# Planner rule that lets the SP queue wait for a slot, per-bank eviction inside two SGU v products, and one residual add done by an accumulating DMA

A Trainium2 kernel in Tile, reviewed for correctness before it was run.

## The reference

~~~python
import jax, jax.numpy as jnp
from jax import lax
import numpy as np
D_MODEL = 1024
BATCH = 1
SEQ = 512
DEPTH = 2
N_MIXERS = 3
POOL_WINDOWS = (2, 4, 8, 16)
POOL_GROUPS = len(POOL_WINDOWS)
POOL_GROUP_DIM = D_MODEL // POOL_GROUPS
SGU_CHUNK = 128
SGU_WIDTH = D_MODEL
SGU_HEAD_DIM = 128
SGU_HEADS = SGU_WIDTH // SGU_HEAD_DIM
MLA_HEADS = 16
MLA_Q_LORA = 256
MLA_KV_LORA = 128
MLA_NOPE = 128
MLA_ROPE = 64
MLA_V = 128
ROPE_THETA = 10000.0
Q_BLOCK = 128
D_FF = 4 * D_MODEL
RMS_EPS = 1e-6
LN_EPS = 1e-5
MAX_POS_OFFSET = 4096
N_POOL_LAYERS = len(range(0, DEPTH, N_MIXERS))
N_SGU_LAYERS = len(range(1, DEPTH, N_MIXERS))
N_MLA_LAYERS = len(range(2, DEPTH, N_MIXERS))
kernel_name = 'hybrid_pool_sgu_mla_decoder'
def rmsnorm(x, g):
    xf = x.astype(jnp.float32)
    y = xf * lax.rsqrt(jnp.mean(xf * xf, axis=-1, keepdims=True) + RMS_EPS)
    return (y * g.astype(jnp.float32)).astype(x.dtype)
def layernorm(x, g, b):
    xf = x.astype(jnp.float32)
    mu = jnp.mean(xf, axis=-1, keepdims=True)
    xc = xf - mu
    var = jnp.mean(xc * xc, axis=-1, keepdims=True)
    y = xc * lax.rsqrt(var + LN_EPS)
    return (y * g.astype(jnp.float32) + b.astype(jnp.float32)).astype(x.dtype)
def modulate(h, shift, scale):
    return h * (1.0 + scale[:, None, :]) + shift[:, None, :]
def pool_mixer(h, w, scale):
    B_, S_, _ = h.shape
    hf = h.astype(jnp.float32).reshape(B_, S_, POOL_GROUPS, POOL_GROUP_DIM)
    cs = jnp.cumsum(hf, axis=1)
    cs = jnp.concatenate([jnp.zeros_like(cs[:, :1]), cs], axis=1)
    t = jnp.arange(S_, dtype=jnp.float32)
    outs = []
    for gi, win in enumerate(POOL_WINDOWS):
        csg = cs[:, :, gi]
        upper = csg[:, 1:]
        lower = jnp.concatenate([jnp.zeros_like(csg[:, :win - 1]), csg[:, :S_ - win + 1]], axis=1)
        count = jnp.minimum(t + 1.0, float(win))[None, :, None]
        outs.append((upper - lower) / count - hf[:, :, gi])
    pooled = jnp.stack(outs, axis=2).astype(h.dtype)
    y = jnp.einsum('bsgc,gcd->bsgd', pooled, w).reshape(B_, S_, D_MODEL)
    return y * scale
def sgu_mixer(h, w_in, ln_g, ln_b, w_s, b_s, w_out):
    B_, S_, _ = h.shape
    z = jax.nn.gelu(h @ w_in, approximate=False)
    u, v = jnp.split(z, 2, axis=-1)
    v = layernorm(v, ln_g, ln_b)
    nc = S_ // SGU_CHUNK
    v = v.reshape(B_, nc, SGU_CHUNK, SGU_HEADS, SGU_HEAD_DIM)
    mask = jnp.tril(jnp.ones((SGU_CHUNK, SGU_CHUNK), dtype=bool))
    ws = jnp.where(mask[None], w_s, 0)
    mixed = jnp.einsum('hts,bnshc->bnthc', ws, v) + b_s.T[None, None, :, :, None]
    gated = u * mixed.reshape(B_, S_, SGU_WIDTH)
    return gated @ w_out
def apply_rope(x, cos, sin):
    x1, x2 = jnp.split(x, 2, axis=-1)
    return jnp.concatenate([x1 * cos - x2 * sin, x2 * cos + x1 * sin], axis=-1)
def mla_mixer(h, positions, w_dq_dkv, q_norm_g, kv_norm_g, w_uq, w_ukv, w_o):
    B_, S_, _ = h.shape
    lat = h @ w_dq_dkv
    c_q, c_kv, k_rope = jnp.split(lat, [MLA_Q_LORA, MLA_Q_LORA + MLA_KV_LORA], axis=-1)
    c_q = rmsnorm(c_q, q_norm_g)
    c_kv = rmsnorm(c_kv, kv_norm_g)
    q = (c_q @ w_uq).reshape(B_, S_, MLA_HEADS, MLA_NOPE + MLA_ROPE)
    q_nope, q_rope = jnp.split(q, [MLA_NOPE], axis=-1)
    kv = (c_kv @ w_ukv).reshape(B_, S_, MLA_HEADS, MLA_NOPE + MLA_V)
    k_nope, v = jnp.split(kv, [MLA_NOPE], axis=-1)
    inv_freq = ROPE_THETA ** (-jnp.arange(0, MLA_ROPE, 2, dtype=jnp.float32) / MLA_ROPE)
    ang = positions.astype(jnp.float32)[..., None] * inv_freq
    cos, sin = jnp.cos(ang), jnp.sin(ang)
    q_rope = apply_rope(q_rope.astype(jnp.float32), cos[:, :, None], sin[:, :, None]).astype(h.dtype)
    k_rope = apply_rope(k_rope.astype(jnp.float32), cos, sin).astype(h.dtype)
    sm_scale = (MLA_NOPE + MLA_ROPE) ** -0.5
    nb = S_ // Q_BLOCK
    def to_blocks(t):
        return jnp.moveaxis(t.reshape(B_, nb, Q_BLOCK, *t.shape[2:]), 1, 0)
    k_idx = jnp.arange(S_)
    def attend_block(args):
        qn, qr, blk = args
        s = jnp.einsum('bqhd,bkhd->bhqk', qn, k_nope, preferred_element_type=jnp.float32)
        s = s + jnp.einsum('bqhr,bkr->bhqk', qr, k_rope, preferred_element_type=jnp.float32)
        q_idx = blk * Q_BLOCK + jnp.arange(Q_BLOCK)
        causal = k_idx[None, :] <= q_idx[:, None]
        s = jnp.where(causal[None, None], s * sm_scale, -1e30)
        p = jax.nn.softmax(s, axis=-1).astype(v.dtype)
        return jnp.einsum('bhqk,bkhd->bqhd', p, v)
    out = lax.map(attend_block, (to_blocks(q_nope), to_blocks(q_rope), jnp.arange(nb)))
    out = jnp.moveaxis(out, 0, 1).reshape(B_, S_, MLA_HEADS * MLA_V)
    return out @ w_o
def sq_relu_mlp(h, w1, w2):
    return jnp.square(jax.nn.relu(h @ w1)) @ w2
def setup_inputs(seed: int = 0) -> dict:
    key = jax.random.key(seed)
    ks = jax.random.split(key, 32)
    f32 = jnp.float32
    def nrm(k, shape, std):
        return jax.random.normal(k, shape, f32) * std
    def gain(k, shape):
        return 1.0 + 0.1 * jax.random.normal(k, shape, f32)
    x = jax.random.normal(ks[0], (BATCH, SEQ, D_MODEL), f32)
    c = jax.random.normal(ks[1], (BATCH, D_MODEL), f32)
    offset = jax.random.randint(ks[2], (BATCH, 1), 0, MAX_POS_OFFSET, dtype=jnp.int32)
    positions = (offset + jnp.arange(SEQ, dtype=jnp.int32)[None, :]).astype(jnp.int32)
    return {
        'x': x,
        'c': c,
        'positions': positions,
        'ada_w': nrm(ks[3], (DEPTH, D_MODEL, 6 * D_MODEL), 0.5 * D_MODEL ** -0.5),
        'ada_b': nrm(ks[4], (DEPTH, 6 * D_MODEL), 0.02),
        'norm_mix_g': gain(ks[5], (DEPTH, D_MODEL)),
        'norm_mlp_g': gain(ks[6], (DEPTH, D_MODEL)),
        'pool_w': nrm(ks[7], (N_POOL_LAYERS, POOL_GROUPS, POOL_GROUP_DIM, POOL_GROUP_DIM), POOL_GROUP_DIM ** -0.5),
        'pool_scale': gain(ks[8], (N_POOL_LAYERS, D_MODEL)),
        'sgu_w_in': nrm(ks[9], (N_SGU_LAYERS, D_MODEL, 2 * SGU_WIDTH), D_MODEL ** -0.5),
        'sgu_ln_g': gain(ks[10], (N_SGU_LAYERS, SGU_WIDTH)),
        'sgu_ln_b': nrm(ks[11], (N_SGU_LAYERS, SGU_WIDTH), 0.02),
        'sgu_w_s': nrm(ks[12], (N_SGU_LAYERS, SGU_HEADS, SGU_CHUNK, SGU_CHUNK), SGU_CHUNK ** -0.5),
        'sgu_b_s': gain(ks[13], (N_SGU_LAYERS, SGU_HEADS, SGU_CHUNK)),
        'sgu_w_out': nrm(ks[14], (N_SGU_LAYERS, SGU_WIDTH, D_MODEL), SGU_WIDTH ** -0.5),
        'mla_w_dq_dkv': nrm(ks[15], (N_MLA_LAYERS, D_MODEL, MLA_Q_LORA + MLA_KV_LORA + MLA_ROPE), D_MODEL ** -0.5),
        'mla_q_norm_g': gain(ks[16], (N_MLA_LAYERS, MLA_Q_LORA)),
        'mla_kv_norm_g': gain(ks[17], (N_MLA_LAYERS, MLA_KV_LORA)),
        'mla_w_uq': nrm(ks[18], (N_MLA_LAYERS, MLA_Q_LORA, MLA_HEADS * (MLA_NOPE + MLA_ROPE)), MLA_Q_LORA ** -0.5),
        'mla_w_ukv': nrm(ks[19], (N_MLA_LAYERS, MLA_KV_LORA, MLA_HEADS * (MLA_NOPE + MLA_V)), MLA_KV_LORA ** -0.5),
        'mla_w_o': nrm(ks[20], (N_MLA_LAYERS, MLA_HEADS * MLA_V, D_MODEL), (MLA_HEADS * MLA_V) ** -0.5),
        'mlp_w1': nrm(ks[21], (DEPTH, D_MODEL, D_FF), D_MODEL ** -0.5),
        'mlp_w2': nrm(ks[22], (DEPTH, D_FF, D_MODEL), D_FF ** -0.5),
        'final_g': gain(ks[23], (D_MODEL,)),
    }
def reference(x, c, positions, ada_w, ada_b, norm_mix_g, norm_mlp_g, pool_w, pool_scale,
              sgu_w_in, sgu_ln_g, sgu_ln_b, sgu_w_s, sgu_b_s, sgu_w_out,
              mla_w_dq_dkv, mla_q_norm_g, mla_kv_norm_g, mla_w_uq, mla_w_ukv, mla_w_o,
              mlp_w1, mlp_w2, final_g):
    c_act = jax.nn.silu(c)
    for i in range(DEPTH):
        mod = c_act @ ada_w[i] + ada_b[i]
        sh1, sc1, g1, sh2, sc2, g2 = jnp.split(mod, 6, axis=-1)
        h = modulate(rmsnorm(x, norm_mix_g[i]), sh1, sc1)
        kind, j = i % N_MIXERS, i // N_MIXERS
        if kind == 0:
            y = pool_mixer(h, pool_w[j], pool_scale[j])
        elif kind == 1:
            y = sgu_mixer(h, sgu_w_in[j], sgu_ln_g[j], sgu_ln_b[j], sgu_w_s[j], sgu_b_s[j], sgu_w_out[j])
        else:
            y = mla_mixer(h, positions, mla_w_dq_dkv[j], mla_q_norm_g[j], mla_kv_norm_g[j],
                          mla_w_uq[j], mla_w_ukv[j], mla_w_o[j])
        x = x + g1[:, None, :] * y
        h = modulate(rmsnorm(x, norm_mlp_g[i]), sh2, sc2)
        x = x + g2[:, None, :] * sq_relu_mlp(h, mlp_w1[i], mlp_w2[i])
    return rmsnorm(x, final_g)
_drawn_inputs = setup_inputs
def setup_inputs(seed=0):
    import zlib
    import numpy as np
    out = dict(_drawn_inputs(seed))
    spreads = {}
    factors = {'sgu_ln_g': 4.263, 'sgu_ln_b': 25.86, 'sgu_b_s': 2.839}
    for name, (base, spread) in spreads.items():
        noise = np.random.default_rng([zlib.crc32(name.encode()), seed]).standard_normal(out[name].shape)
        drawn = base * np.exp(spread * noise) if base else spread * noise
        out[name] = __import__('jax').numpy.asarray(drawn.astype(out[name].dtype))
    for name, factor in factors.items():
        out[name] = (out[name] * factor).astype(out[name].dtype)
    return out
~~~

## The kernel before

This version passed the check below.

Parts that the change does not touch are left out, as marked.

~~~python
from contextlib import ExitStack
import concourse.bass as bass
import concourse.tile as tile
from concourse import mybir
from concourse._compat import with_exitstack
F32 = mybir.dt.float32
F32R = mybir.dt.float32r
AF = mybir.ActivationFunctionType
ALU = mybir.AluOpType
PSUM = bass.MemoryType.PSUM
PE = mybir.EngineType.PE
P = 128
D = 1024
S = 512
KD = D // P
NT = S // P
HEADS = 8
RMS_EPS = 1e-6
LN_EPS = 1e-5
SWEEP = 7
LATE = 6
LINE = 128
BASE = 32
V_C, V_ADAB, V_MIX, V_MLP, V_PS, V_LNG, V_LNB, V_N = 0, 8, 104, 120, 136, 144, 152, 160
# ... lines 25 to 30 left out
LOADS = """
# ... lines 32 to 34 left out
WORK = """
# ... lines 36 to 38 left out
    be00 m10 be01 m12 sm00 qm13 qm12 bt30 m23 qm10 be30 qm23 fin1 m20 win1 m21 pd1 m22 qm20 qm21 qm22 win2
    fin2 pr3 g2 bt31 qg2 pr2 pd2 be31 gf2 sm03 sm33 ad2 sm02 sm30 pr5 g3 pr4 qg3 sm32 g4 gf3 sm31 sm01 g5P
    ad3 qg4 bt11 gf4 qg5 ad4 gf5 bt10 sk4 ad5 be10 be11 sm10 sk5V sm12 n00P ss4 sm11V hi0 sm13V ss5 n01P qn00
    s3 n31P qn01 bt21 tot diag nf0 be21 bt20 be20 lo0 qn31
"""
SPIN = 3
EARLY = 2
SPILL = (5, 7)
COLUMNS = (0, 5, 8, 10, 12, 14, 16, 17, 19, 21, 23, 24, 26, 28, 30, 31, 33, 35, 37, 38, 41, 44, 47, 50)
LEAD = dict(SP=0.0, POOL=0.0, ACT=9.0, DVE=9.0, PE=13.0, fresh=7.0, wait=.5, look=16, gap=2.0)
A_PARTS = ((0, 0, 1, 2, 7), (0, 0, 0, 1, 2))
class Plan:
    HOP = 0.08
    QUEUED = 2.5
    SPARE = 3.0
    def __init__(self):
        self.ops, self.on, self.allocs, self.caps, self.fresh = [], False, {}, {}, set()
    def engine(self, real, name, pools=None):
        plan = self
        class Proxy:
            def __getattr__(_, attr):
                f = getattr(real, attr)
                if not callable(f) or attr[0].isupper():
                    return f
                def call(*a, **kw):
                    if not plan.on:
                        return f(*a, **kw)
                    plan.record(name, attr, f, a, kw)
                return call
        return Proxy()
    def pool(self, real, fresh=False):
        plan = self
        class Pool:
            def tile(_, *a, **kw):
                t = real.tile(*a, **kw)
                if plan.on:
                    plan.allocs.setdefault(t.tensor.tag, []).append(t.tensor.name)
                    plan.caps[t.tensor.tag] = t.tensor.bufs or t.tensor.tag_meta.bufs
                    if fresh:
                        plan.fresh.add(t.tensor.tag)
                return t
        return Pool()
    def record(self, name, attr, f, a, kw):
        aps = [x for x in a if hasattr(x, "tensor")]
        out = [kw["out"]] if "out" in kw else aps[:1]
        ins = [x for x in aps if x is not out[0]] + [x for k, x in kw.items() if k not in ("out", "accum_out") and hasattr(x, "tensor")]
        if "accum_out" in kw:
            out.append(kw["accum_out"])
        self.ops.append((name, attr, lambda: f(*a, **kw), out, ins, kw))
    @staticmethod
    def words(ap):
# ... lines 90 to 156 left out
    def run(self, lead):
# ... lines 158 to 160 left out
        N = len(ops)
# ... lines 162 to 186 left out
        for i, o in enumerate(ops):
            if o[0] == "PE":
                at[i] = t
                t += cost[i][0]
        late = [0.0] * N
        for i in range(N - 1, -1, -1):
            rest = 0 if any(tag[x].startswith("hb") for x in self.tiles[i]) else 5
            x = min([late[j] - cost[j][1] for j in succs[i] if j > i], default=t + rest)
            if i in at:
                x = min(x, at[i] + cost[i][1])
            late[i] = x
        left = [len(p) for p in self.preds]
        when = [0.0] * N
        done = [None] * N
        start = [None] * N
        ready = {e: [] for e in ("PE", "DVE", "ACT", "POOL", "SP")}
        pe = [i for i, o in enumerate(ops) if o[0] == "PE"]
        ppos = 0
        opened, nxt, held, togo = set(), {t: 0 for t in order}, {t: len(before[t]) for t in order}, {x: len(u) for x, u in users.items()}
        place = {x: (t, k) for t, a in order.items() for k, x in enumerate(a)}
        def fits(i):
            need = {}
            for x in self.tiles[i]:
                if x in place and x not in opened:
                    t, k = place[x]
                    if t in self.fresh and now < lead["fresh"] or k != nxt[t] + need.get(t, 0) or held[t] + need.get(t, 0) >= caps[t]:
                        return False
                    need[t] = need.get(t, 0) + 1
            return True
        lock = {i for i, o in enumerate(ops) if o[0] == "POOL" and o[1] == "tensor_tensor"}
        gap = {i for i in sorted(lock)[:-NT] if any(ops[j][0] == "DVE" and i in self.preds[j] for j in succs[i])}
        due = set()
        spot = {i: k for k, i in enumerate(pe)}
        sums = [0.0]
        for i in pe:
            sums.append(sums[-1] + cost[i][0])
        last = [max((spot[j] for j in p if j in spot), default=-1) for p in self.preds]
        unstarted = [sum(j not in spot for j in p) for p in self.preds]
        eta = [0.0] * N
        soon = {e: set() for e in ready}
        def seen(j):
            k = last[j]
            return 0.0 if k < ppos else max(free["PE"], now) + sums[k + 1] - sums[ppos] + 0.165
        def yields(e, i):
            end = now + cost[i][0]
            for j in soon[e]:
                if last[j] >= ppos + lead["look"]:
                    continue
                slack = late[j] - cost[j][1]
                at = max(eta[j], seen(j))
                if j != i and at < end + 0.15 and slack < end + lead["wait"] and late[i] - cost[i][1] > max(slack, at) + cost[j][0] and fits(j):
                    return True
            return False
        for j in range(N):
            if not unstarted[j] and last[j] >= 0:
                soon[ops[j][0]].add(j)
        events, now, free = [], 0.0, {e: lead[e] for e in ready}
        lines, moved_to, epoch = {e: [] for e in ready}, 0.0, 0
        def flow(t):
# ... lines 246 to 250 left out
        def landing():
# ... lines 252 to 255 left out
            if ends:
                w, e = min(ends)
                heapq.heappush(events, (max(now, now + w), -2, epoch, e))
        for e in (*ready, "fresh"):
            heapq.heappush(events, (lead[e], -1))
        for i in range(N):
            if any(ap.space == PSUM and ap.tensor.name not in place for ap in ops[i][3] + ops[i][4]):
                when[i] = lead["PE"]
            if not left[i] and ops[i][0] != "PE":
                heapq.heappush(ready[ops[i][0]], (late[i], i))
        count = 0
        while count < N:
            moved = True
            while moved:
                moved = False
                for e in ready:
                    if e == "DVE" and any(i in gap and when[i] <= now + 1e-9 and k - cost[i][1] < now + lead["gap"] for k, i in ready["POOL"]):
                        continue
                    if free[e] > now + 1e-9 or e == "SP" and sum(x[0] for x in lines[e]) > self.QUEUED or len(lines[e]) > 6:
                        continue
                    if e == "PE":
                        pick = pe[ppos] if ppos < len(pe) and not left[pe[ppos]] and when[pe[ppos]] <= now + 1e-9 and fits(pe[ppos]) else None
                    else:
                        pick, back = None, []
                        while ready[e]:
                            k, i = heapq.heappop(ready[e])
                            if e == "DVE" and due and i not in due:
                                back.append((k, i))
                                continue
                            if when[i] <= now + 1e-9 and fits(i) and not (e in ("DVE", "ACT") and not due and yields(e, i)) and not (i in lock and free["DVE"] > now + 1e-9):
                                pick = i
                                break
                            back.append((k, i))
                        for x in back:
                            heapq.heappush(ready[e], x)
                    if pick is None:
                        continue
                    i = pick
                    if e == "PE":
                        ppos += 1
                    for x in self.tiles[i]:
                        if x in place and x not in opened:
                            t, _ = place[x]
                            opened.add(x)
                            nxt[t] += 1
                            held[t] += 1
                    start[i] = now
                    if ops[i][1] == "dma_start":
                        issue = 0.85 if e == "POOL" else 0.35
                        free[e] = now + issue
                        flow(now)
                        row = min(x.free_size() for x in (*ops[i][3], *ops[i][4]))
                        lines[e].append([cost[i][0] + 0.01, cost[i][0] * min(1, 2048 / row), i])
                        landing()
                        end = now + cost[i][1] + sum(x[0] for x in lines[e][:-1])
                    else:
                        free[e] = now + cost[i][0]
                        end = now + cost[i][1]
                        if i in gap:
                            due.update(j for j in succs[i] if ops[j][0] == "DVE" and i in self.preds[j] and left[j] == 1 and fits(j))
                        due.discard(i)
                        heapq.heappush(events, (end, i))
                    heapq.heappush(events, (free[e], -1))
                    soon[e].discard(i)
                    for j in succs[i]:
                        if i in self.preds[j]:
                            unstarted[j] -= i not in spot
                            eta[j] = max(eta[j], end)
                            if not unstarted[j]:
                                soon[ops[j][0]].add(j)
                    moved = True
            if not events:
                stuck = [(e, ops[r[0][1]][1]) for e, r in ready.items() if r]
# ... lines 329 to 357 left out
def decoder_kernel(ctx: ExitStack, tc: tile.TileContext, xtok, vecs, fgrow, ada0, ada1, pool_w, w1s, w1, w1f, w1b, w2, w_v, w_u, w_o, wsT, ws, bs, out):
    nc = tc.nc
    plan = Plan()
    V, A, G, T, Y = (plan.engine(e, n) for e, n in ((nc.vector, "DVE"), (nc.scalar, "ACT"), (nc.gpsimd, "POOL"), (nc.tensor, "PE"), (nc.sync, "SP")))
    ORDERED = {mybir.EngineType.Pool}
    ctx.enter_context(tc.manual_schedule(engines={PE}))
    big = plan.pool(ctx.enter_context(tc.tile_pool(name="big", bufs=1)))
    w4 = plan.pool(ctx.enter_context(tc.tile_pool(name="w4", bufs=3)))
    wts = plan.pool(ctx.enter_context(tc.tile_pool(name="wts", bufs=5)))
    cp = plan.pool(ctx.enter_context(tc.tile_pool(name="cp", bufs=1)))
    sm = plan.pool(ctx.enter_context(tc.tile_pool(name="sm", bufs=3)))
    ps = plan.pool(ctx.enter_context(tc.tile_pool(name="ps", bufs=4, space=PSUM)))
    xz = plan.pool(ctx.enter_context(tc.tile_pool(name="xz", bufs=4, space=PSUM)))
    ALL = slice(None)
    tok = [slice(P * t, P * t + P) for t in range(NT)]
    def shift(pool, words):
        if words % LINE:
            pool.tile([P, words % LINE], F32, name="shift", tag=f"shift{len(shifts)}", bufs=1)
# ... lines 376 to 379 left out
    def bank(name, pool=None):
        pool = pool or ps
        o = pool.tile([P, S], F32, name=name, tag="mm" if pool is ps else "xz")
# ... lines 383 to 389 left out
    vec = cp.tile([P, V_N], F32, name="vec")
    Y.dma_start(vec, vecs)
    ones = cp.tile([P, P], F32, name="ones")
    V.memset(ones, 1.0)
    mhalf = cp.tile([P, 4], F32, name="mhalf")
    G.memset(mhalf, -0.5)
    ident = cp.tile([P, P], F32, name="ident")
    G.memset(ident, 0.0)
    G.affine_select(out=ident, in_=ident, compare_op=ALU.not_equal, fill=1.0, base=0, pattern=[[-1, P]], channel_multiplier=1)
    mods = [cp.tile([P, 48], F32, name=f"mods{i}") for i in range(2)]
    scl = [[cp.tile([P, KD], F32, name=f"scl{i}{n}") for n in range(2)] for i in range(2)]
    GAP = 16
    shift(big, BASE - GAP)
    def hparts():
        return [[big.tile([P, 4, S], F32R, name="hb", tag=f"hb{h}{q}") for q in range(2)] for h in range(2)]
    h_ = [hparts()]
    x_ = [big.tile([P, 2, D], F32, name=f"x{h}", tag=f"x{h}") for h in range(2)]
    shift(big, GAP)
    cb = big.tile([P, D], F32, name="cb")
    gb_ = [big.tile([P, D], F32, name="gb", tag="gb")]
# ... lines 410 to 417 left out
    def raw4(src):
        r = w4.tile([P, D], F32, name="raw", tag="w4")
        Y.dma_start(r, src)
        return r
    def wtile(tag, dt=F32R):
        return wts.tile([P, D], dt, name=tag, tag=tag)
# ... lines 424 to 434 left out
    LO = "o0 o1 u5 u7 v41".split()
    def split_d(r, src=None):
        h, l = wpair()
        latest[0] = h
# ... lines 439 to 442 left out
    def cut(hl_, *ix):
        return hl_[0][ix], hl_[1][ix]
    def pairs(w, q):
        return [t.rearrange("p (h s) -> p s h", h=2)[:, S // 2 * q : S // 2 * q + S // 2] for t in w]
    def apart(m):
# ... lines 448 to 452 left out
    def in_row(t):
        if len(t.shape) == 2:
            return t.rearrange("p (h s) -> p h s", h=2)
        return t.rearrange("p a (h s) -> p a h s", h=2)
    def mm3(o, w, m, first, last, two=None, half=None, **kw):
        (wh, wl), (mh, ml) = w, m
        if len(mh.shape) > len(o.shape):
# ... lines 460 to 479 left out
    pmv = {}
    def ada_load(src, get):
        r = get()
        Y.dma_start(r, src)
        return r
    def ada_tile(i, t, r, late=False):
        b, j = divmod(t, 2)
        if j == 0:
            pmv[i, b] = sm.tile([P, 2], F32, name="pmv", tag="pmv")
# ... lines 489 to 493 left out
    def get_gb():
        return big.tile([P, D], F32, name="ada", tag="gb")
# ... lines 496 to 499 left out
    def get4():
        return w4.tile([P, D], F32, name="ada", tag="w4")
    h32, xd = [], []
    dram = plan.pool(ctx.enter_context(tc.tile_pool(name="dram", bufs=1, space=bass.MemoryType.DRAM)))
    def spill(h, queue=G):
        xd.append(dram.tile([P, 2, D], F32, name=f"xd{h}{len(h32)}"))
        queue.dma_start(xd[h], x_[h])
    def spread_cols(cols, name):
        po = bank("pb")[0:KD, 0:P]
        T.transpose(po, cols, ident)
        r = sm.tile([KD, P], F32, name="line", tag="line", bufs=1)
        A.activation(r, po, AF.Copy)
        line = dram.tile([KD, P], F32, name=name)
        G.dma_start(line, r)
        gb_[0] = big.tile([P, D], F32, name="gb", tag="gb")
        G.dma_start(gb_[0], line.rearrange("(o k) p -> o (k p)", o=1).to_broadcast([P, D]))
    def power(v, n):
        r = sm.tile([P, n], F32, name="rr", tag=f"rr{n}")
        G.tensor_tensor(r, v, mhalf[:, 0:n], ALU.pow)
        return r
    def rsqrt(src, mul, eps, n):
        v = sm.tile([P, n], F32, name="rv", tag=f"rv{n}")
        V.tensor_scalar(v, src, mul, eps, ALU.mult, ALU.add)
        return power(v, n)
    vy = plan.pool(ctx.enter_context(tc.tile_pool(name="vy", bufs=1)))
    def ytile(name):
        return vy.tile([P, NT, D], F32, name=name, tag="y")
# ... lines 527 to 530 left out
    with (
        tc.tile_pool(name="st", bufs=1) as st,
        tc.tile_pool(name="st2", bufs=2) as st2,
    ):
        W = P + 16
        band = st.tile([P, 2, 4, W], F32, name="band")
# ... lines 537 to 543 left out
        edge = st.tile([P, 16], F32, name="edge")
# ... lines 545 to 553 left out
        ss = cp.tile([P, NT], F32, name="ss")
        sqs = {e: st.tile([P, D], F32, name=f"sq{j}") for j, e in enumerate((V, A))}
        def squares(out, t, c, on):
            j = sqs[on][:, 0 : c.stop - c.start]
            if on is A:
# ... lines 559 to 561 left out
        ca = st.tile([P, KD], F32, name="ca")
# ... lines 563 to 570 left out
        sel = st.tile([P, 1], F32, name="sel")
        V.tensor_reduce(sel, ident.rearrange("p (a b) -> p b a", b=32)[:, 0:1], mybir.AxisListType.X, ALU.add)
        bandr = st.tile([P, NT, 4, W], F32, name="bandr")
        rt = []
        v0 = st.tile([P, NT], F32, name="v0")
        r0 = st.tile([P, NT], F32, name="r0")
# ... lines 577 to 584 left out
        pw = st.tile([P, KD, 256], F32, name="pw")
# ... lines 586 to 590 left out
        def load(name):
            kind, d = name.rstrip("0123456789"), [int(c) for c in name if c.isdigit()]
            for j, (pool, tag) in enumerate(places(name)):
                r = pool.tile([P, D], F32, name="ada", tag=tag) if pool is w4 else wtile(tag, F32)
# ... lines 595 to 607 left out
        def loads():
            def free(pool, tag):
                bufs = 3 if pool is w4 else 5
                return len(taken[tag]) < bufs or taken[tag][-bufs]
# ... lines 612 to 617 left out
        def column(name, out):
# ... lines 619 to 627 left out
            parts_of[name] = st2.tile([P, P], F32, name="prt", tag="prt", bufs=4)
# ... lines 629 to 640 left out
        b0 = st.tile([P, KD], F32, name="b0")
        pm4 = [sm.tile([P, 4], F32, name="pm4", tag=f"pm4{g}", bufs=1) for g in range(4)]
        pmg, gains = {}, {}
        mg = st.tile([P, 2 * KD], F32, name="mg")
# ... lines 645 to 671 left out
        def pooled(g):
            for k in (2 * g, 2 * g + 1):
                pds[k] = st2.tile([P, S], F32, name="pd", tag=f"pd{k % 2}")
# ... lines 675 to 683 left out
        def square(k, on=A):
            sqk[k] = st2.tile([P, S], F32, name="sqk", tag="sqk")
# ... lines 686 to 702 left out
        def turned(g):
            for k in (2 * g, 2 * g + 1):
                A.activation(xf[:, k], pxs.pop(k), AF.Copy)
        def back(g, h):
            b = pbs[g, h] = bank("px").rearrange("p (t c) -> p t c", t=2)
            for k in (2 * g, 2 * g + 1):
                for q in range(2):
                    T.transpose(b[:, q, P * (k % 2) : P * (k % 2) + P], xf[:, k, tok[2 * h + q]], ident)
        def backed(g, h, on=A):
            o, b = x_[h][:, :, 256 * g : 256 * g + 256], pbs.pop((g, h))
            if on is A:
# ... lines 714 to 718 left out
        def n_(k, j):
            if k not in pm2:
                pm2[k] = sm.tile([P, 2], F32, name="pm2", tag="pmv")
# ... lines 722 to 730 left out
        def sweep_load(k):
            r = st2.tile([P, D], F32, name="raw", tag="raw")
# ... lines 733 to 742 left out
        s3 = sm.tile([P, NT], F32, name="s3", tag="s3", bufs=1)
        diag = st.tile([P, NT, P], F32, name="diag")
        ht, rbs = {}, []
        TOK = [g for g in range(4) if f"sm{g}0" in WORK]
        ssg = st.tile([P, NT, 4], F32, name="ssg")
        def sums_of(g, t, on=A):
            g_ = TOK.index(g)
            squares(ssg[:, t, g_ : g_ + 1], t, slice(256 * g, 256 * g + 256), on)
# ... lines 751 to 766 left out
        def norm_hi(k):
            t = ht[k] = st2.tile([P, S], F32, name="ht", tag="ht")
# ... lines 769 to 823 left out
    ORDER = (1, 5, 6, 3, 7, 2, 4)
    ORDER1 = (1, 2, 5, 6, 3, 7, 4)
    ORDER2 = "10 20 11 21 12 13 50 51 22 52 53 60 61 23 62 63 30 31 32 70 33 71 72 73 40 41 42 43"
    IN_X = (1, 6, 7, 4)
    CHAIN = {5: (0, 1), 6: (1, 1), 4: (1, 0)}
# ... lines 829 to 831 left out
    FROM = (3, 1)
    def mlp(i, first, extra, last, ending):
        if True:
            g, y_ = {}, []
            early = [gq.tile([P, 2, D], F32, name="rg", tag="g")] if FROM[i] < 3 - i else []
            def y(t, dh):
                if not y_:
                    y_.append(ytile("y"))
# ... lines 840 to 842 left out
            def new_g(c, j):
                g[c, j] = gq.tile([P, 2, 4, S // 2], F32, name="g", tag="g")
# ... lines 845 to 867 left out
            def a_parts(step):
                def a(r, j):
                    return x32[:, 4 * j : 4 * j + 4, 256 * r : 256 * r + 256]
                def operand(pool, tag):
                    o = pool.tile([P, 2, 4, 256], F32R, name="as", tag=tag)
# ... lines 873 to 890 left out
            def blk(c, j, r, n):
                if (c, j, r, n) not in blks:
                    q = quad_at(c, j) - quad_at(*first_quad)
                    if (r, n) == (1, 0):
                        o = w4.tile([P, D], F32, name="raw", tag="w4")
                    elif (r, n) == (0, 0):
                        o = (chained or chained.append(hx.tile([P, 2, D], F32, name="tr", tag="t0")) or chained)[0][:, q % 2]
# ... lines 898 to 929 left out
            XS, ZS = {}, []
# ... lines 931 to 958 left out
            HOME = ((hx, "hx"), (big, "hb00"), (hx, "t0"), (big, "hb10"))
# ... lines 960 to 962 left out
            def operand_of(c, m):
# ... lines 964 to 970 left out
                ops_.append(pool.tile([P, 2, 4, 2, P], F32R, name="op", tag=tag))
                return ops_[-1][:, 0], ops_[-1][:, 1]
            def block_at(c, r, n):
# ... lines 974 to 979 left out
                elif (c, n) in ((0, 0), (2, 1)):
                    t = [w4.tile([P, D], F32, name="raw", tag="w4") for q in range(2)]
                else:
                    t = big.tile([P, 4, S], F32, name="b", tag="x0" if (c, n) == (0, 1) else "x1")
# ... lines 984 to 990 left out
            def p_prep(u):
                c, m = u
                a = quad(c, *{1: (0, 0), 2: (0, 1), 5: (1, 0), 6: (1, 0), 3: (1, 0), 7: (0, 0), 4: (1, 1)}[m])
                if m == 1:
                    pool, tag = HOME[c]
                    chain[c] = pool.tile([P, 4, S], F32, name="bt", tag=tag)
# ... lines 997 to 1044 left out
            XB, ZB, SB = {}, {}, {}
# ... lines 1046 to 1077 left out
            def evict(m, hf, po, n=None):
# ... lines 1079 to 1086 left out
                elif m == 7:
                    A.activation(y(t, 0), po, AF.Copy, scale=-1.0)
                    last(t, S, S, y(t, 0), y(t, 1))
                elif n is None:
                    last(t, 0, S, po)
                else:
                    last(t, S // 2 * n, S // 2, po)
            done = first(put)
            units = [("f", divmod(f, 8)) for f in range(done, 4 * FROM[i])]
            at = []
            for q in range(FROM[i], 8):
                units += [("s", (*divmod(q, 2), m)) for m in (ORDER1 if q == FROM[i] < 3 - i else ORDER)]
                at.append(len(units) - 1)
            units += [("p", (int(u[1]), int(u[0]))) for u in ORDER2.split()]
            for n in at:
                units[n : n + 2] = units[n + 1], units[n]
            prep = {"f": f_prep, "s": s_prep, "p": p_prep}
# ... lines 1104 to 1114 left out
            ready = {}
            extra, at = list(extra), 0
            for n, (kind, u) in enumerate(units):
                for m in range(n, ahead(n)):
                    if m not in ready:
                        ready[m] = prep[units[m][0]](units[m][1])
                while at < len(extra) and extra[at][0] <= n:
                    extra[at][1]()
                    at += 1
                for step in range(5):
                    if A_PARTS[i][step] == n:
                        a_parts(step)
                run[kind](u, ready.pop(n))
    sums = {}
    def gated(t, c0, n, src, y=None, on=A):
        tmp = sm.tile([P, S], F32, name="tmp", tag="tmp")[:, 0:n]
        xt = X(t)[:, c0 : c0 + n]
        if y is not None:
            V.tensor_tensor(y, y, src, ALU.add)
        V.tensor_tensor(tmp, src if y is None else y, gb_[0][:, c0 : c0 + n], ALU.mult)
        V.tensor_tensor(xt, xt, tmp, ALU.add)
        if on is None:
            return
        if t not in sums:
            sums[t] = sm.tile([P, 4], F32, name="sums", tag=f"sums{t}", bufs=1), []
        s, cs = sums[t]
        if on is A:
            A.activation(tmp, xt, AF.Square, scale=D**-0.5, accum_out=s[:, len(cs) : len(cs) + 1])
        else:
            V.scalar_tensor_tensor(tmp, xt, 1.0 / D, xt, ALU.mult, ALU.mult, accum_out=s[:, len(cs) : len(cs) + 1])
        cs.append(c0)
        if len(cs) == 2:
            V.tensor_scalar(s[:, 3:4], s[:, 0:1], s[:, 1:2], RMS_EPS, ALU.add, ALU.add)
        elif len(cs) == 3:
            V.tensor_tensor(s[:, 3:4], s[:, 3:4], s[:, 2:3], ALU.add)
    def rms(t):
        return power(sums.pop(t)[0][:, 3:4], 1)
    xs_, hq, vb0 = [], [], []
    def scaled_rows(hf, on_v=False):
        xs = []
        if not hf:
            xs_[:] = [hx.tile([P, 2, D], F32, name="xs", tag="t0") if h32 else gq.tile([P, 2, D], F32, name="xs", tag="g")]
        for r in range(2):
# ... lines 1158 to 1160 left out
            else:
                A.activation(t, X(2 * hf + r), AF.Copy, scale=rms(2 * hf + r))
            xs.append(t)
        return xs
    def normed(hf, i, n, xs=None, ks=range(0, KD, 2)):
        xs = xs or scaled_rows(hf, True)
        c = slice(256 * hf, 256 * hf + 256)
        for k in ks:
            px = bank("px")
# ... lines 1170 to 1173 left out
            for q in range(2):
                a, b = scl[i][n][:, k + q : k + q + 1], mod(i, c_sh(n, k + q))
                if q:
                    A.activation(tt[:, q], px[:, 256:512], AF.Identity, bias=b, scale=a)
                else:
                    V.tensor_scalar(tt[:, q], px[:, 0:256], a, b, ALU.mult, ALU.add)
            parts(H(slice(k, k + 2), c), tt)
    def reload(h):
        x_[h] = big.tile([P, 2, D], F32, name=f"x{h}", tag=f"x{h}")
# ... lines 1183 to 1193 left out
    def modulation(q, get):
        return lambda: ada_tile(*column_at(q), ada_load(ada1[q], get))
    def modulation_late(q, n, get, wait=4):
        r = []
        return [(n, lambda: r.append(ada_load(ada1[q], get))), (n + wait, lambda: ada_tile(*column_at(q), r[0], True))]
    def ending0():
        h_[0] = hparts()
        vb0.append(gq.tile([P, 4, S], F32, name="vb", tag="g"))
# ... lines 1202 to 1204 left out
        hq.extend(gq.tile([P, 4, S], F32, name="hq", tag="g") for _ in range(2))
        normed(0, 1, 0, xs)
    shift(vy, BASE)
    gq_ = ctx.enter_context(tc.tile_pool(name="gq", bufs=8))
    hx_ = ctx.enter_context(tc.tile_pool(name="hx", bufs=1))
# ... lines 1210 to 1216 left out
    mlp(0, first0, sorted(ex, key=lambda x: x[0]), gated, ending0)
    def blocks(src, n):
        w = []
        for q in range(4):
# ... lines 1221 to 1225 left out
    CHAIN_ = {5: (0, 1), 6: (1, 1), 4: (1, 0)}
# ... lines 1227 to 1233 left out
    def h_sum(m):
# ... lines 1235 to 1243 left out
        o = gq.tile([P, 2, 4, 256], F32R, name="hs", tag="g")
# ... lines 1245 to 1251 left out
    VB = {}
# ... lines 1253 to 1256 left out
    def v_load(r, n):
        if (r, n) == (1, 0):
            t = [w4.tile([P, D], F32, name="raw", tag="w4") for _ in range(2)]
        else:
            if (r, n) == (1, 1):
                VB[r, n, 0] = hx.tile([P, 4, S], F32, name="vb", tag="t0")
            else:
                VB[r, n, 0] = gq.tile([P, 4, S], F32, name="vb", tag="g")
# ... lines 1265 to 1268 left out
    def v_prep(m):
# ... lines 1270 to 1276 left out
        b = VB[{2: (1, 0), 3: (1, 1), 7: (0, 1)}.get(m, (0, 0))]
        src = {2: (1, 0), 3: (1, 1), 1: (0, 0)}.get(m)
        w = [split_d(b[q], src and wv_at(*src, q)) if f"v{m}{q}" in LO else split(b[q]) for q in range(2)]
        if m == 5 and True:
            for q in range(2):
                V.tensor_tensor(b[q], b[q], VB[1, 1][q], ALU.add)
        elif m in (1, 5, 6):
            G.dma_start(whole_(VB[0, 0, 0]), wv_at(*CHAIN_[{1: 5, 5: 6, 6: 4}[m]]), accum_op=ALU.add)
        if m == 2:
            v_load(1, 1)
        elif m == 3:
            v_load(0, 1)
            G.dma_start(whole_(VB[0, 1, 0]), wv_at(1, 1), accum_op=ALU.add)
        return w
    VX, VZ, VS = {}, {}, {}
    def v_run(m, w):
        banks = VX if m in (1, 6, 7, 4) else VS if m == 2 else VZ
        start, stop = m in (1, 5, 2), m in (4, 3, 2)
        if start:
            for hf in range(2):
                banks[hf] = bank("po", ps if m == 5 else xz)
        h, l = sums_h[m]
        for p in range(4):
            for hf in range(2):
                c = slice(P * hf, P * hf + P)
                mm3(banks[hf], (h[:, p, c], l[:, p, c]), pairs(w[p // 2], p % 2), start and p == 0, stop and p == 3, skip_group_check=True)
            if m == 2 and p == 1:
                normed(1, 1, 0, late_xs, (4, 6, 0))
        if m == 2:
            normed(1, 1, 0, late_xs, (2,))
        for hf in range(2):
            po = banks[hf]
            r, n = {1: (0, 0), 5: (1, 1), 6: (0, 1), 3: (0, 1), 7: (1, 1), 2: (0, 0), 4: (1, 0)}[m]
            o = vt[2 * r + hf][:, n]
            if m in (1, 5) or m in (6, 3) and "v" not in half_:
                A.activation(o, po, AF.Copy, scale=-1.0 if m == 6 else 1.0)
                if m in (6, 3) and hf:
                    half_.append("v")
                continue
            if m in (2, 3):
                V.tensor_tensor(o, o, po, ALU.add)
            elif m in (7, 6):
                V.tensor_tensor(o, o, po, ALU.subtract)
            A.activation(o, po if m == 4 else o, AF.Gelu, accum_out=v_sum(2 * r + hf, n))
    vs_ = {}
    def v_sum(t, n):
        if t not in vs_:
            vs_[t] = sm.tile([P, 8], F32, name="vs", tag=f"vs{t}", bufs=1)
        return vs_[t][:, n : n + 1]
    def v_norm(t):
        v, s = vt[t], vs_[t]
        c = [s[:, q : q + 1] for q in range(8)]
        V.tensor_scalar(c[2], c[0], c[1], -(D**-1.5), ALU.add, ALU.mult)
        for ch in range(2):
            q = sm.tile([P, S], F32, name="tmp", tag="tmp")
            A.activation(q, v[:, ch], AF.Square, bias=c[2], scale=D**-0.5, accum_out=c[3 + ch])
        V.tensor_scalar(c[5], c[3], c[4], LN_EPS, ALU.add, ALU.add)
        r = power(c[5], 1)
        V.tensor_scalar(c[6], c[2], r, D**0.5, ALU.mult, ALU.mult)
        A.activation(v, v, AF.Identity, bias=c[6], scale=r)
    ur = hx.tile([P, 2, D], F32, name="ur", tag="hx")
    wu, pu = {}, {}
# ... lines 1339 to 1343 left out
    def u_run(n, w, part=None):
        if n not in pu:
            pu[n] = bank("po")
        po = pu[n]
        c = ALL if part is None else slice(256 * part, 256 * part + 256)
        for k in range(KD):
            mm3(po[:, c], cut(w, ALL, k), apart(H(k, c)), k == 0, k == KD - 1)
        if part == 0:
            return
        if n % 4 == 0 and n // 4 == len(us):
            us.append(gq.tile([P, 4, S], F32, name="u", tag="g"))
        x = us[n // 4][:, n % 4]
        if part is None:
            A.activation(in_row(x), in_turn(po), AF.Gelu)
        else:
            x, po = x.rearrange("p (r c) -> p r c", r=2), po.rearrange("p (r c) -> p r c", r=2)
            A.activation(in_row(x), in_turn(po), AF.Gelu)
    wb = gq.tile([P, 2, HEADS, P], F32, name="wsbs", tag="g")
    def rows():
# ... lines 1363 to 1370 left out
        rs = sm.tile([P, HEADS], F32, name="rs", tag="rs", bufs=1)
        V.tensor_reduce(rs, w, mybir.AxisListType.X, ALU.add)
        return rs
    def spread_rows(rs):
        po = bank("pb")[0:HEADS, 0:P]
        T.transpose(po, rs, ident)
        r = sm.tile([HEADS, P], F32, name="line", tag="line", bufs=1)
        A.activation(r, po, AF.Copy)
        line = dram.tile([HEADS, P], F32, name="rowsum")
# ... lines 1380 to 1392 left out
    def do_gate(hd):
        po, x = pm_.pop(hd), us[hd // 4][:, hd % 4]
        V.tensor_tensor(x, po, x, ALU.mult)
        if hd // 4 not in gts:
            gts[hd // 4] = [gq.tile([P, 4, S], F32R, name="gt", tag="g") for _ in range(2)]
# ... lines 1398 to 1406 left out
    def get_q():
        if not pair_:
            t = gq.tile([P, 2, D], F32, name="ada", tag="g")
# ... lines 1410 to 1412 left out
    SEQ = "v1 v2 u0a c1 u1a r0 u0b v5 c1 u2 v6 c1 c1 v3 u1b c1 r1 u3 v7 c1 c1 n0 v4 c1 c1 n2 n3 c1 n1 u4 c1 u5 u6 c1 m1 m0 m2 c1 m3 g0 g1 m4 s0 g2 g3 m5 u7 g4 m7 m6 g5 g6 g7".split()
    prods = [x for x in SEQ if x[0] in "vu" and not x.endswith("b")]
    rs = []
    for x in SEQ:
# ... lines 1417 to 1432 left out
        else:
            if x in prods:
                at = prods.index(x)
                for y in prods[at : at + 2]:
                    if y not in ready:
                        ready[y] = v_prep(int(y[1])) if y[0] == "v" else u_prep(int(y[1]))
            if x == "v2":
                late_xs = scaled_rows(1, True)
            if kind == "v":
                v_run(n, ready.pop(x))
# ... lines 1443 to 1452 left out
    for dh in range(2):
        wo = wo_[dh]
        early = tuple(range(KD))
        n_ = 6 if dh == 0 else KD
        pos = {}
        for t, ks in [(t, early[:n_]) for t in range(3)] + [(t, early[n_:]) for t in range(3)] + [(3, early)]:
            if t not in pos:
                pos[t] = bank("po", xz)
            for k in ks:
                mm3(pos[t], cut(gt[k], ALL, tok[t]), wo(k), k == 0, k == early[-1])
            if early[-1] in ks:
                gated(t, S * dh, S, pos[t])
                for _ in range(2):
                    if ex:
                        ex.pop(0)()
                if (dh, t) == (0, 2):
                    wo_[1] = blocks(w_o[1], 1)
                if dh == 1 and t == 2:
                    normed(0, 1, 1)
                    spill(0)
    def first1(put):
        n = 4
        wf = [split(raw4(w1f[f]), 1 if f else 4) for f in range(n)]
        wf = [(h.rearrange("p (k c) -> p k c", k=KD), l.rearrange("p (k c) -> p k c", k=KD)) for h, l in wf]
        pos = [bank("po", xz) for _ in range(n)]
        for hf in range(2):
            c = slice(256 * hf, 256 * hf + 256)
            for f in range(n):
                if hf == 0 and f < 2:
                    mm3_late(pos[f][:, c], [cut(wf[f], ALL, k) for k in range(KD)], [apart(H(k, c)) for k in range(KD)])
                    continue
                for k in range(KD):
                    mm3(pos[f][:, c], cut(wf[f], ALL, k), apart(H(k, c)), k == 0, k == KD - 1)
                    if (hf, f, k) == (0, n - 2, LATE):
                        normed(1, 1, 1)
                        spill(1)
        for f in range(n):
            put(f, pos[f].rearrange("p (r c) -> p r c", r=2))
        return n
    fgb = []
    def load_fg():
        fgb.append(cb)
        Y.dma_start(fgb[0], fgrow.rearrange("(o a) -> o a", o=1).to_broadcast([P, D]))
    def last1(t, c0, n, src, y=None):
        end = len(sums.get(t, (0, ()))[1]) == (2 if t == NT - 1 else 1)
        gated(t, c0, n, src, y, V if end and t == NT - 1 else A)
        c = slice(c0, c0 + n)
        if t < NT - 2:
            if end:
                r = rms(t)
                for j in range(2):
                    c = slice(S * j, S * j + S)
                    V.scalar_tensor_tensor(X(t)[:, c], X(t)[:, c], r, fgb[0][:, c], ALU.mult, ALU.mult)
                    Y.dma_start(out[t, :, j], X(t)[:, c])
# ... lines 1507 to 1576 left out
def kernel(**inputs):
# ... lines 1578 to 1581 left out
    for name, a in _lay_out(inputs).items():
        arrays[f"in_{name}"] = a
        args.append(nc.dram_tensor(f"in_{name}", a.shape, mybir.dt.from_np(a.dtype), kind="ExternalInput").ap())
    args.append(nc.dram_tensor("out_0", (4, P, 2, S), F32, kind="ExternalOutput").ap())
# ... lines 1586 to 1591 left out
~~~

## The change

The change aims to shorten stalls around the SGU layer. The planner may keep SP idle briefly when a more urgent load is about to get its slot from TensorE, so a less urgent load does not get ahead of it. In v products 3 and 7 the matmuls run one output bank at a time, so the first bank is evicted while the second is still being computed. One residual add after the output projection moves from VectorE to an accumulating DMA on the GpSimd queue, which relieves VectorE.

~~~diff
--- before.py
+++ after.py
@@ -44,9 +44,9 @@
 SPIN = 3
 EARLY = 2
 SPILL = (5, 7)
 COLUMNS = (0, 5, 8, 10, 12, 14, 16, 17, 19, 21, 23, 24, 26, 28, 30, 31, 33, 35, 37, 38, 41, 44, 47, 50)
-LEAD = dict(SP=0.0, POOL=0.0, ACT=9.0, DVE=9.0, PE=13.0, fresh=7.0, wait=.5, look=16, gap=2.0)
+LEAD = dict(SP=0.0, POOL=0.0, ACT=9.0, DVE=9.0, PE=13.0, fresh=7.0, wait=.5, look=16, gap=2.0, hold=230)
 A_PARTS = ((0, 0, 1, 2, 7), (0, 0, 0, 1, 2))
 class Plan:
     HOP = 0.08
     QUEUED = 2.5
@@ -226,8 +226,22 @@
         soon = {e: set() for e in ready}
         def seen(j):
             k = last[j]
             return 0.0 if k < ppos else max(free["PE"], now) + sums[k + 1] - sums[ppos] + 0.165
+        def freed(j):
+            at = 0.0
+            for x in self.tiles[j]:
+                if x in place and x not in opened:
+                    t, k = place[x]
+                    for u in users[order[t][k - caps[t]]] if k >= caps[t] else ():
+                        if u in spot and done[u] is None:
+                            at = max(at, max(free["PE"], now) + sums[spot[u] + 1] - sums[ppos] + 0.165)
+            return at
+        def holds(i, back):
+            for _, j in back:
+                if ops[j][1] == "dma_start" and when[j] <= now + 1e-9 and now < lead["hold"] and now < freed(j) < now + 2.0 and late[i] > late[j] + 1.0:
+                    return True
+            return False
         def yields(e, i):
             end = now + cost[i][0]
             for j in soon[e]:
                 if last[j] >= ppos + lead["look"]:
@@ -281,9 +295,9 @@
                             k, i = heapq.heappop(ready[e])
                             if e == "DVE" and due and i not in due:
                                 back.append((k, i))
                                 continue
-                            if when[i] <= now + 1e-9 and fits(i) and not (e in ("DVE", "ACT") and not due and yields(e, i)) and not (i in lock and free["DVE"] > now + 1e-9):
+                            if when[i] <= now + 1e-9 and fits(i) and not (e in ("DVE", "ACT") and not due and yields(e, i)) and not (e == "SP" and holds(i, back)) and not (i in lock and free["DVE"] > now + 1e-9):
                                 pick = i
                                 break
                             back.append((k, i))
                         for x in back:
@@ -1125,15 +1139,18 @@
                     if A_PARTS[i][step] == n:
                         a_parts(step)
                 run[kind](u, ready.pop(n))
     sums = {}
-    def gated(t, c0, n, src, y=None, on=A):
+    def gated(t, c0, n, src, y=None, on=A, moved=False):
         tmp = sm.tile([P, S], F32, name="tmp", tag="tmp")[:, 0:n]
         xt = X(t)[:, c0 : c0 + n]
         if y is not None:
             V.tensor_tensor(y, y, src, ALU.add)
         V.tensor_tensor(tmp, src if y is None else y, gb_[0][:, c0 : c0 + n], ALU.mult)
-        V.tensor_tensor(xt, xt, tmp, ALU.add)
+        if moved:
+            G.dma_start(xt, tmp, accum_op=ALU.add)
+        else:
+            V.tensor_tensor(xt, xt, tmp, ALU.add)
         if on is None:
             return
         if t not in sums:
             sums[t] = sm.tile([P, 4], F32, name="sums", tag=f"sums{t}", bufs=1), []
@@ -1288,37 +1305,43 @@
             v_load(0, 1)
             G.dma_start(whole_(VB[0, 1, 0]), wv_at(1, 1), accum_op=ALU.add)
         return w
     VX, VZ, VS = {}, {}, {}
+    def v_evict(m, hf, po):
+        r, n = {1: (0, 0), 5: (1, 1), 6: (0, 1), 3: (0, 1), 7: (1, 1), 2: (0, 0), 4: (1, 0)}[m]
+        o = vt[2 * r + hf][:, n]
+        if m in (1, 5) or m in (6, 3) and "v" not in half_:
+            A.activation(o, po, AF.Copy, scale=-1.0 if m == 6 else 1.0)
+            if m in (6, 3) and hf:
+                half_.append("v")
+            return
+        if m in (2, 3):
+            V.tensor_tensor(o, o, po, ALU.add)
+        elif m in (7, 6):
+            V.tensor_tensor(o, o, po, ALU.subtract)
+        A.activation(o, po if m == 4 else o, AF.Gelu, accum_out=v_sum(2 * r + hf, n))
     def v_run(m, w):
         banks = VX if m in (1, 6, 7, 4) else VS if m == 2 else VZ
         start, stop = m in (1, 5, 2), m in (4, 3, 2)
         if start:
             for hf in range(2):
                 banks[hf] = bank("po", ps if m == 5 else xz)
         h, l = sums_h[m]
-        for p in range(4):
-            for hf in range(2):
-                c = slice(P * hf, P * hf + P)
-                mm3(banks[hf], (h[:, p, c], l[:, p, c]), pairs(w[p // 2], p % 2), start and p == 0, stop and p == 3, skip_group_check=True)
-            if m == 2 and p == 1:
+        steps = [(p, hf) for p in range(4) for hf in range(2)]
+        if m in (3, 7):
+            steps.sort(key=lambda x: x[1])
+        for p, hf in steps:
+            c = slice(P * hf, P * hf + P)
+            mm3(banks[hf], (h[:, p, c], l[:, p, c]), pairs(w[p // 2], p % 2), start and p == 0, stop and p == 3, skip_group_check=True)
+            if p == 3 and m != 2 and (hf or m in (3, 7)):
+                for q in (hf,) if m in (3, 7) else range(2):
+                    v_evict(m, q, banks[q])
+            if m == 2 and hf and p == 1:
                 normed(1, 1, 0, late_xs, (4, 6, 0))
         if m == 2:
             normed(1, 1, 0, late_xs, (2,))
-        for hf in range(2):
-            po = banks[hf]
-            r, n = {1: (0, 0), 5: (1, 1), 6: (0, 1), 3: (0, 1), 7: (1, 1), 2: (0, 0), 4: (1, 0)}[m]
-            o = vt[2 * r + hf][:, n]
-            if m in (1, 5) or m in (6, 3) and "v" not in half_:
-                A.activation(o, po, AF.Copy, scale=-1.0 if m == 6 else 1.0)
-                if m in (6, 3) and hf:
-                    half_.append("v")
-                continue
-            if m in (2, 3):
-                V.tensor_tensor(o, o, po, ALU.add)
-            elif m in (7, 6):
-                V.tensor_tensor(o, o, po, ALU.subtract)
-            A.activation(o, po if m == 4 else o, AF.Gelu, accum_out=v_sum(2 * r + hf, n))
+            for hf in range(2):
+                v_evict(m, hf, banks[hf])
     vs_ = {}
     def v_sum(t, n):
         if t not in vs_:
             vs_[t] = sm.tile([P, 8], F32, name="vs", tag=f"vs{t}", bufs=1)
@@ -1460,9 +1483,9 @@
                 pos[t] = bank("po", xz)
             for k in ks:
                 mm3(pos[t], cut(gt[k], ALL, tok[t]), wo(k), k == 0, k == early[-1])
             if early[-1] in ks:
-                gated(t, S * dh, S, pos[t])
+                gated(t, S * dh, S, pos[t], moved=(dh, t) == (0, 0))
                 for _ in range(2):
                     if ex:
                         ex.pop(0)()
                 if (dh, t) == (0, 2):
~~~

## The check

The check is the build for the chip, then a run in the instruction-level simulator with its race detector on. The run must end, and the outputs must be finite and agree with the reference within bounds. The ways it can end:

A. it passes
B. a data race: two accesses to the same memory (SBUF, PSUM or DRAM) that nothing orders, a PSUM bank conflict among them
C. a semaphore race: a wait that different increments can meet, or an increment or clear that is not ordered with a wait and can change what the wait sees
D. deadlock or hang: instructions wait on each other for ever, whether the build finds the cycle, the simulator stops, or the run times out
E. NaN or inf turns up in an output or on the way
F. wrong values: finite, but they differ from the reference by more than the check allows
G. a read of memory that was never written or still holds another tile's data, or an access out of bounds
H. the build refuses the kernel: no space, an operand or instruction that the hardware rules do not allow, or a check of the builder such as low-precision accumulation
I. the chip stops the program with an error

## The review, before the run

**Accumulating DMA in `gated`.** Only `(dh, t) == (0, 0)` takes this path. VectorE writes `tmp`. `G.dma_start(xt, tmp, accum_op=ALU.add)` then reads `tmp` and updates `xt`. After that, `A.activation(tmp, xt, AF.Square, ...)` reads `xt` and overwrites `tmp`.
- Both hazards, the read of `xt` and the overwrite of `tmp`, are on declared operands, so the framework orders ScalarE behind DMA completion.
- `record` takes `aps[:1]`, which is `xt`, as output and `tmp` as input. The accumulate's hidden read of `xt` is covered because a write is already ordered after earlier writers and readers.
- The Trainium skill's DMA page ties accumulation to the GpSimd queue, and `G` is that queue. It also warns about unordered accesses to the same bytes. The nearby `t == 1` update touches another row of `x_[0]`, and a previous reload of `x_[0]` is an ordinary write-after-write dependency.
- Both sides are F32, `[128, 512]`, unit step, with each destination named once. There is no cast and the sum is the same fp32 add.
- The kernel already accumulates by DMA into SBUF, in `v_prep`. An SBUF source is the newer part in the visible code.
- The `tmp` tag has three slots. This one is held longer; its last user is still the ScalarE square, so a cycle is unlikely.

**PSUM banks in `v_run`.** For m = 3 and 7 the stable sort gives (0..3, hf 0), then (0..3, hf 1).
- Neither m is in `(1, 5, 2)`, so `start` is false and no bits are cleared. `stop` for m = 3 still falls on p = 3 of each bank.
- `banks[0]` and `banks[1]` are separate `[P, S]` F32 tiles of 2 KiB, one bank each. Evicting bank 0 while TensorE writes bank 1 is not a collision under the Trainium skill's PSUM page.
- Product 4 continues on `VX` after 7. Its write to each bank is ordered behind that bank's eviction.

**Eviction counts.** For m in 1, 4, 5, 6 the test fires once, at (3, 1), and evicts both halves. For 3 and 7 it fires at (3, 0) and (3, 1), one half each. For m = 2 it never fires; the loop under the final `if m == 2` evicts both. Every product therefore evicts twice, never four times.

**`half_` state.** `SEQ` runs v6 before v3. Product 6 copies both halves with scale -1 and appends `"v"` only at hf 1. Product 3 then takes the add branch for both halves. The signs and the `(r, n)` map are unchanged.

**Weights and sums.** Both `w[0]` and `w[1]` must now stay live through the first half. Both are made in `v_prep` before the run, and the release of `w[0]` is later. The `h`, `l` slices use the same `c`.

**The `normed` call for m = 2.** It is now guarded by `hf and p == 1`, which fires once, after both halves of p = 1, as before.

**Planner.** `holds` changes only SP order; dependencies and slot order still go through `left` and `fits`.
- `freed` indexes `order[t][k - caps[t]]` only when `k >= caps[t]`. It reads `spot`, `free`, `ppos` at call time, after they exist.
- With no unfinished TensorE user it returns 0, so `now < freed(j)` is false and nothing is held.
- The risk is TensorE itself waiting for the held load i. `freed` would then stay about `now + 0.2..2.0` and the event list could empty. That needs i to feed a matmul no later than the slot's old user, while `late[i] > late[j] + 1.0`. A consumer chain for j over a microsecond longer could produce it, but urgent loads normally have the smaller `late`. The rule also ends at 230.

The place deserving least trust is `holds`, because a wrong hold would stop the planner at build. Next is the SBUF-to-SBUF accumulate.

Chances: A 81%, B 3%, C 1%, D 6%, E 1%, F 3%, G 1%, H 3%, I 1%.

Forecast: A.

## The result

The version passed the check. It also gave the right result on a Trainium2 chip.

## Which parts matter

Each of these was run through the same check:

- the change without its part at lines 230 to 285 (from `def yields(e, i):`) of the kernel before: passed the check

## Why

The version passed the check. With the planner part left out, the rest also passed. The hold on SP is therefore not needed for correctness, and with it in place the build still ended.

**SP hold.** `holds` can only refuse a load `i` that is otherwise ready and fits. It does so for a more urgent load `j` in `back` whose slot TensorE is expected to free within two microseconds: `now < freed(j) < now + 2.0`. It changes neither `left`, `fits` nor the slot order, so a hold can reorder SP work but not remove a dependency.

The danger is planner progress. If TensorE itself needed the held load, `freed(j)` would stay a little ahead of `now` and no event might remain. The bound `now < lead["hold"]` would not help there, because `now` moves only with events. `late[i] > late[j] + 1.0` makes that case unlikely but does not exclude it by construction. The build shows that the planner did not get stuck in this schedule. Whether the hold ever fires, and what it gains, is not shown.

**Eviction in `v_run`.** For m = 3 and 7, `steps.sort(key=lambda x: x[1])` is stable and gives p = 0..3 of half 0, then p = 0..3 of half 1. The condition `p == 3 and m != 2 and (hf or m in (3, 7))` is true at (3, 0) and (3, 1), and `(hf,) if m in (3, 7) else range(2)` evicts one half each time. For m = 1, 4, 5 and 6 it is true only at (3, 1), which evicts both. Product 2 evicts in its own tail. Each product evicts each half once.

Each half has its own full-bank F32 tile, so reading bank 0 while TensorE fills bank 1 meets neither the same data nor the same bank. Products 3 and 7 have `start` false, so they clear nothing. Product 4 goes on adding in `VX` after product 7 was read; it touches the same tiles, so it is ordered behind those reads.

A small slip would have been to keep `range(2)` for products 3 and 7. At (3, 0) that would read bank 1 without this product's matmuls, apply Gelu, and then repeat the subtract or add on the result at (3, 1). The values would be finite and wrong (not run).

**Accumulating DMA.** For one call, VectorE writes `tmp`, the DMA adds it to `xt`, and ScalarE then squares `xt` back into `tmp`. All three name `xt` or `tmp` as operands, so the framework orders DMA behind the product, and ScalarE behind the DMA's completion. That covers the read of `xt` and the overwrite of `tmp`. In the plan, `record` lists `xt` as output and `tmp` as input, which gives the planner the same pairs to order. The add is F32 on both sides and each destination element is named once. The Trainium skill's page "DMA: Bandwidth & Descriptors" allows accumulation only from GpSimd, which `G` is; issuing it on `Y` would have broken that rule (not run).

**What is not settled.** Only the planner part was left out in a run of its own. The eviction and DMA parts were not left out singly, so their safety rests on the two passes, the chip run and the code. The helper `X` is not printed, and `mm3` only in part.

## On a chip

The version also gave the right result on a Trainium2 chip, so the SBUF-to-SBUF accumulate and the early bank reads are not left to the simulator alone. One right result does not show every timing: an unordered write that lands between an accumulating DMA's read and its write is lost, so safety on other runs still rests on the completion wait the framework places. Whether the change is faster on the chip is not shown.

## The review in hindsight

The forecast was right. The deciding step was counting the evictions per product over the new `steps` order and checking that products 3 and 7 have `start` false and separate banks. That closed the largest rewrite in the change by reading alone.

The review named `holds` as the place of least trust, and described the real hazard: TensorE waiting for the load being held while `freed` stays just ahead. It answered that partly with likelihood, "urgent loads normally have the smaller `late`", which is not a proof. It also offered "The rule also ends at 230" as a limit, but `now` stops when the event list empties, so that bound would not rescue a stuck planner. The build settled the point, and the run without the planner part shows that correctness does not depend on it.

The DMA argument was sound: it tied the read of `xt` and the overwrite of `tmp` to declared operands and checked the queue and dtype.

## What to carry to other kernels

When a loop is reordered so that one output is finished before another, list every (step, output) pair and count that each output is read once, after its last write, and from a bank no other engine is reading or writing at that time. When an elementwise add moves to an accumulating DMA, check that it is issued from GpSimd, that no destination element is named twice, that it waits for the earlier accesses to those bytes, and that the next access to the destination and the next writer of the source both wait for its completion. When a scheduler gains a rule for leaving a queue idle, ask which event ends the idleness if the engine it waits for is itself waiting on that queue; a time limit does not help if time moves only with events.
